# Hybrid transformer block: sparse, linear and cross attention, gated feed-forward

A Trainium2 kernel in Tile, and a series of changes to it. Each change is traced through the code, then its result is given.

The kernel normalises 512 tokens of width 2048, projects them, runs eight sparse-attention heads and gated linear-attention heads, adds cross attention to 256 memory rows, and ends with a gated feed-forward layer built from seven block products. Most fp32 matmul operands are split into a high and a low fp32r part, and `mm3` adds three matmuls into a PSUM bank for each product of such operands. Weights come in on the sync queue, while spills and rearranged stores go through DRAM tiles on the GpSimd queue. `Flows` steps Python generators, such as `nsa_head`, between the projections' matmuls, so it fixes the order in which the code writes the tiles of heads that overlap. Slots of tagged pools and dependencies traced between tile accesses order the engines, and `in_turn` adds an edge from a DMA to the latest matmul.

## The inputs

The reference program's inputs, by name, type and shape:

~~~text
x: float32 [1, 512, 2048]
mem: float32 [1, 256, 2048]
g_mix: float32 [1, 2048]
w_in: float32 [1, 2048, 5672]
b_nsa_gate: float32 [1, 24]
g_q: float32 [1, 128]
g_kc: float32 [1, 128]
g_ks: float32 [1, 128]
g_kw: float32 [1, 128]
pe_k: float32 [1, 32, 128]
pe_v: float32 [1, 32, 128]
w_ck1: float32 [1, 4096, 256]
w_ck2: float32 [1, 256, 128]
w_cv1: float32 [1, 4096, 256]
w_cv2: float32 [1, 256, 128]
g_nsa_out: float32 [1, 128]
w_gk2: float32 [1, 16, 512]
b_gk: float32 [1, 512]
g_gla_out: float32 [1, 256]
w_out: float32 [1, 2048, 2048]
g_cross: float32 [1, 2048]
g_mem: float32 [1, 2048]
w_cq: float32 [1, 2048, 512]
w_ck: float32 [1, 2048, 512]
w_cv: float32 [1, 2048, 512]
g_cq: float32 [1, 128]
g_ck: float32 [1, 128]
w_co: float32 [1, 512, 2048]
g_ffn: float32 [1, 2048]
w_gu: float32 [1, 2048, 11264]
w_down: float32 [1, 5632, 2048]
~~~

## The kernel

This version passes the check below. Parts that the changes do not touch are left out, as marked.

~~~python
import math
from contextlib import ExitStack
import numpy as np
import concourse.bass as bass
import concourse.tile as tile
from concourse import mybir
from concourse._compat import with_exitstack
F32 = mybir.dt.float32
F32R = mybir.dt.float32r
U32 = mybir.dt.uint32
AF = mybir.ActivationFunctionType
OP = mybir.AluOpType
AX = mybir.AxisListType
T = 512
D = 2048
KT = D // 128
MEM = 256
NT = T // 128
D_FF = 5632
NF = D_FF // 128
KP = KT // 2
NB = D_FF // 512
AHEAD = 150
EVICT = 170
NK = NF // 2
NH = 8
GH = 4
GATE_NORM = 16.0
EPS = 1e-6
HEAD_SCALE = 128.0 ** -0.5
LEVELS = (64, 32, 16, 8, 4, 2, 1)
UM = {s: (n // 5, 256 * (n % 5)) for n, s in enumerate(LEVELS)}
UM[0] = 1, 512
POFF = (0, 128, 384, 768)
PTB = 1
MIX_ORDER = (0, 1, 4, 5, 2, 3, 8, 9, 10, 11, 12, 6, 13, 14, 15, 7)
IN_ORDER = (1, 2, 8, 3, 9, 4, 10, 5, 11, 6, 12, 7, 13)
TOFF = (0, 512, 896, 1152)
W_SUM, W_NORM, W_LEVEL = 3, 2, 2
FIRST_SUM, LAST_SUM = 70, 576
WARM = 18
X_AT = ("KV", (5, 6, 9, 8, 4, 11, 0, 3, 2, 7)), ("KS", (15, 12, 13, 14)), ("q1", (1,)), ("on", (10,))
OC = "M", "M", "on", "KV"
SV = {}
_n = 0
for _name, _w in (("g_mix", 16), ("g_cross", 16), ("g_mem", 16), ("g_ffn", 16), ("g_q", 1), ("g_kc", 1),
                  ("g_ks", 1), ("g_kw", 1), ("g_nsa", 1), ("g_gla", 2), ("b_gk", 4), ("g_cq", 1), ("g_ck", 1),
                  ("b_gate", 24), ("pe_k", 32), ("pe_v", 32), ("eps", 1), ("one", 1), ("valid", 4)):
    SV[_name] = (_n, _n + _w)
    _n += _w
NSV = _n
@with_exitstack
def hybrid_block(ctx: ExitStack, tc: tile.TileContext, x_t, mem_t, sv, cmat, umask, w_a, w_r67, w_v, w_vg, w_v3,
                 w_vsw, w_gk2, w_c1, w_c2, w_out, w_cq, w_ck, w_cv, w_co, w_gu, w_down, y_t):
    nc = tc.nc
    V, S, G, PE = nc.vector, nc.scalar, nc.gpsimd, nc.tensor
    const = ctx.enter_context(tc.tile_pool(name="const", bufs=1))
    held = ExitStack()
    pool_b = held.enter_context(tc.tile_pool(name="sbb", bufs=1))
    first = ExitStack()
    pool = first.enter_context(tc.tile_pool(name="sba", bufs=1, side="right"))
    LATE = {"X", "P", "PH", "PL", "Q", "n", "e", "st", "ss", "sm", "mn", "cf"}
    dram = ctx.enter_context(tc.tile_pool(name="dram", bufs=8, space=bass.MemoryType.DRAM))
    psp = ctx.enter_context(tc.tile_pool(name="ps", bufs=1, space=bass.MemoryType.PSUM))
    def sb(shape, tag, bufs, dt=F32):
        return (pool_b if tag in LATE else pool).tile(shape, dt, name=tag, tag=tag, bufs=bufs)
    def small(tag, bufs):
        return sb([128, 32], tag, bufs)
    def triple(tag):
        return small(tag, 2)[:, :3 * NT].rearrange("p (a i) -> p a i", i=NT)
    for tag, n, bufs in (("wh", 1024, 3), ("wl", 1024, 3), ("KS", 544, 4), ("w", 1024, 4)):
        sb([128, n], tag, bufs, F32R if tag in ("wh", "wl") else F32)
    ones_r = pool.tile([128, 128], F32R, name="ones_r")
    for tag, bufs in (("KV", 12), ("on", 3), ("q1", 2), ("rs", 1)):
        sb([128, 512], tag, bufs)
    cm = pool.tile([128, 640], F32, name="cm")
    vc = pool.tile([96, 256], F32R, name="vc")
    sb([128, NT, 32], "pc", 1)
    sb([128, 512], "M", 4)
    sb([128, NT, 3, 32], "pc3", 1)
    def bank(tag):
        return psp.tile([128, 512], F32, name=tag, tag=tag, bufs={"mm": 3, "s": 2, "t": 2, "o": 1}[tag])
    BUFS = {"X": 32, "KV": 12, "M": 4, "Q": 4, "st": 6, "e": 2, "q1": 2, "n": 3, "on": 3, "rs": 1, "ss": 1}
    def row(tag, dt=F32):
        return sb([128, 512], tag, BUFS[tag], dt)
    last_mm = [None]
    def mm(*args, **kw):
        last_mm[0] = PE.matmul(*args, **kw)
    class Flows:
        def __init__(self):
            self.now, self.live, self.marks = 0, [], []
        def start(self, gen):
            f = [0, gen]
            self.live.append(f)
            self.step(f)
        def step(self, f):
            try:
                f[0] = self.now + next(f[1])
            except StopIteration:
                self.live.remove(f)
        def tick(self):
            self.now += 1
            while self.marks and self.marks[0][0] <= self.now:
                self.marks.pop(0)[1]()
            for f in list(self.live):
                if f[0] <= self.now:
                    self.step(f)
        def until(self, ready):
            while not ready():
                self.tick()
        def drain(self):
            self.until(lambda: not self.live)
    flows = Flows()
    td = [dram.tile([128, 2048], F32, name="td", tag="td", bufs=NK) for kp in range(NK)]
    def add_quarters(j, accumulate):
        dst = [td[i % NK][:, 1024 * (i // NK):1024 * (i // NK) + 1024] for i in (j, j - NK)]
        def go():
            if accumulate:
                i = G.dma_start(dst[0], dst[1] if j >= NK else w_down[1, j], accum_op=OP.add, max_dma_last_dim=2048)
            else:
                i = G.dma_start(dst[0], w_down[0 if j >= NK else 3, j % NK])
            tc.add_manual_dep(i.ins, last_mm[0].ins.name,
                              mybir.DependencyInfo(mybir.DependencyClass.Sync, mybir.DependencyReason.DATA),
                              reason="in its turn")
        return go
    gu0 = [dram.tile([128, 2048], F32, name="gu0", tag="gu0", bufs=KP) for kp in range(KP)]
    def add_block(kp, k):
        d = gu0[kp]
        def go():
# ... lines 130 to 135 left out
            tc.add_manual_dep(i.ins, last_mm[0].ins.name,
# ... lines 137 to 145 left out
    def behind(*instructions):
        stack = ExitStack()
        for i in instructions:
            stack.enter_context(tc.issue_after(i.ins))
        return stack
    def split(hi, lo, src, gain=None):
        if gain is None:
            last_split[:] = S.copy(hi, src), V.tensor_sub(lo, src, hi)
        else:
            S.activation(hi, src, AF.Copy, scale=gain)
            V.scalar_tensor_tensor(lo, src, gain, hi, op0=OP.mult, op1=OP.subtract)
    def split_row(src, gain=None, tag="X"):
        pair = row(tag, F32R), row(tag, F32R)
        split(*pair, src, gain)
        return pair
    class Weights:
        def __init__(self, src, cols, cut=1024, ahead=400, raws=(), step=1024):
            self.src, self.cols, self.cut, self.step, self.raws, self.parts = src, cols, cut, step, raws, []
            self.fetched = {}
            if ahead:
                with tc.high_priority(offset=ahead):
                    while len(self.parts) * cut < cols:
                        self.load()
        def pieces(self, p):
            a = p * self.cut
            n = min(self.cut, self.cols - a)
            return a, [slice(b, min(b + self.step, n)) for b in range(0, n, self.step)]
        def fetch(self, p, i=None):
            a, cs = self.pieces(p)
            if p not in self.fetched:
                self.fetched[p] = sb([128, 1280], *self.raws[p]) if self.raws else sb([128, 1024], "w", 4)
            for c in cs if i is None else cs[i:i + 1]:
                nc.sync.dma_start(self.fetched[p][:, c], self.src[:, a + c.start:a + c.stop])
# ... lines 179 to 187 left out
        def __call__(self, a, n):
            if a // self.cut == len(self.parts):
                self.load()
            hi, lo = self.parts[a // self.cut]
            c = a % self.cut
            return hi[:, c:c + n], lo[:, c:c + n]
    def mm3(ps, lhs, rhs, start, stop, again=False):
        mm(ps, lhs[0], rhs[0], start=start, stop=False, skip_group_check=again)
        mm(ps, lhs[0], rhs[1], start=False, stop=False, skip_group_check=again)
        mm(ps, lhs[1], rhs[0], start=False, stop=stop, skip_group_check=again)
    def part(pair, a, n):
        return pair[0][:, a:a + n], pair[1][:, a:a + n]
    def view(t, at, *dims):
        return bass.AP(tensor=t.tensor, offset=t.offset + at, ap=[list(t.ap[0])] + [list(d) for d in dims])
    def early(t, s):
        return view(t, 0, (2 * s, 128 // s), (256 + s, 2), (1, s))
    def late(t, s):
        return view(t, s, (2 * s, 128 // s), (256 - s, 2), (1, s))
    held_vecs = const.tile([128, 192], F32, name="vecs")
    vecs = held_vecs[:, :NSV]
    ident = const.tile([128, 128], F32, name="ident")
    gates = pool.tile([128, NT, 24], F32, name="gates")
    fold = pool.tile([128, 64], F32, name="fold")
    S.dma_start(vecs, sv)
    S.preload_act_table_set("natural_log_exp_and_others")
    dist, cdist = cm[:, 0:512], cm[:, 512:640]
    def vec(name, i=0, p=slice(0, 128)):
        a = SV[name][0] + i
        return vecs[p, a:a + 1]
    eps, one = vec("eps"), vec("one")
    ones = pool.tile([128, 64], F32, name="ones")
# ... lines 219 to 227 left out
    g_q, g_cq = gains[:, 0:1], gains[:, 1:2]
    def inv_rms(dst, src, n, tmp):
        S.activation(dst, src, AF.Ln, bias=eps, scale=1.0 / n)
        S.activation(dst, dst, AF.Exp, scale=-0.5)
        S.activation(tmp, dst, AF.Square)
        V.scalar_tensor_tensor(tmp, src, n * EPS, tmp, op0=OP.add, op1=OP.mult)
        V.tensor_scalar(tmp, tmp, -0.5 / n, 1.5, op0=OP.mult, op1=OP.add)
        V.tensor_mul(dst, dst, tmp)
    def column_sums(sq, cols=T, tag="n", ps="s", wait=1):
        hi, lo = row(tag, F32R)[:, :cols], row(tag, F32R)[:, :cols]
        split(hi, lo, sq)
        yield wait
        ps = bank(ps)[:, :cols]
        mm(ps, ones_r, hi, start=True, stop=False)
        mm(ps, ones_r, lo, start=False, stop=True)
        return ps
    def token_norm(ss, n, cols=T):
        rs = row("rs")[:, :cols]
        ps = yield from column_sums(ss, cols)
        inv_rms(rs, ps, n, row("n")[:, :cols])
        return rs
    def token_norm_col(ss, n, tiles, more=None):
# ... lines 250 to 256 left out
        rc = const.tile([128, 8], F32, name="rc", tag="rc", bufs=4)[:, :tiles]
        inv_rms(rc, ps[:, :tiles], n, const.tile([128, 32], F32, name="rt", tag="rt", bufs=1)[:, :tiles])
        return rc
    def head_norm(ps, rs, gain, dst, cols=T):
        q1 = row("q1")[:, :cols]
        if len(rs.shape) == 3:
# ... lines 263 to 275 left out
    def wide(dt=F32):
        return sb([128, 544], "KS", 4, dt)
    def project(w, src, cols=T, m=128):
        ps = bank("mm")
        for kt in range(len(src)):
            mm3(ps[:m, :cols], w(m * kt, m), src[kt], start=kt == 0, stop=kt == len(src) - 1)
            if kt % (2 * T // cols) == 1:
                flows.tick()
        return ps[:m, :cols]
    def natural(src, lhs, cols, n, before=None, after=None, tags=("mm", "mm", "o", "mm"), each=1):
# ... lines 286 to 300 left out
        return acc
    def natural_end(acc, a, b, r, dst):
        out = []
        for i, t in enumerate(acc):
# ... lines 305 to 314 left out
    def fetch_mem(kt):
        if kt % 2 == 0:
            mem_rows[kt] = row("st")
        c = MEM * (kt % 2)
        nc.sync.dma_start(mem_rows[kt - kt % 2][:, c:c + MEM], mem_t[:, MEM * kt:MEM * kt + MEM])
# ... lines 320 to 341 left out
    def mem_squares():
        with behind(*last_split):
            mem["ss"] = add_squares(mem["ss"])
    def mem_lhs(kt, i):
        if kt == len(mg):
            load_mem(kt)
        return part(mg[kt], 128 * i, 128)
    memkv = {}
    def keep(t, tag, bufs):
        d = dram.tile([128, 512], F32, name=tag, tag=tag, bufs=bufs)
        G.dma_start(d, t)
        return d
    def spill(t):
        d = dram.tile([128, 512], F32, name="spill")
        G.dma_start(d, t)
        return d
    def mem_norm():
        s = mem["ss"][:, :MEM]
        V.tensor_add(s, s, mem["ss"][:, MEM:])
        yield 4
        mem["col"] = token_norm_col(s, D, 2)
    def mem_values(acc):
        while "col" not in mem:
            yield 1
        for i, t in enumerate(natural_end(acc, 0, 512, mem["col"], lambda i: row("Q"))):
            memkv["v", i] = spill(t)
    def mem_keys(acc):
        while "col" not in mem:
            yield 1
        r = mem["col"]
        kn = sb([128, 64], "kn", 1)
        ssq, sc, tmp = [kn[:, 8 * i:8 * i + 8] for i in range(3)]
        for i in range(2):
            sq = row("n")
            S.activation(sq, acc[i], AF.Square, scale=r[:, i:i + 1])
            V.reduce_sum(ssq[:, 4 * i:4 * i + 4], sq.rearrange("p (h d) -> p h d", d=128), axis=AX.X)
        inv_rms(sc, ssq, 128, tmp)
        rows = []
        for i in range(2):
            V.tensor_scalar(sc[:, 4 * i:4 * i + 4], sc[:, 4 * i:4 * i + 4], r[:, i:i + 1], None, op0=OP.mult)
            t = row("Q")
            V.tensor_mul(t.rearrange("p (h d) -> p h d", d=128), acc[i].rearrange("p (h d) -> p h d", d=128),
                         sc[:, 4 * i:4 * i + 4, None].to_broadcast([128, 4, 128]))
            rows.append(t)
        yield 8
        for a in range(2):
            tp = bank("t")
            for h in range(2):
                for i in range(2):
                    c = MEM * h + 128 * i
                    PE.transpose(tp[:, c:c + 128], rows[i][:, 256 * a + 128 * h:256 * a + 128 * h + 128], ident)
            ck = row("Q")
            S.activation(ck, tp, AF.Copy, scale=vec("g_ck"))
            memkv["k", a] = spill(ck)
            yield 1
    acc_v = [bank("mm"), bank("o")]
    acc_k = [bank("t"), bank("t")]
    for kq in range(4):
        if kq:
            with tc.high_priority(offset=40):
                while len(mg) < 4 * kq + 4:
                    load_mem(len(mg))
        if kq % 2:
            wv, wk = [Weights(w[kq], 2048, ahead=0) for w in (w_cv, w_ck)]
        else:
            wv = Weights(w_cv[kq], 2048, ahead=0, raws=(("P", 2), ("P", 2)), step=1024 if kq else 512)
            wk = Weights(w_ck[kq], 2048, ahead=0, raws=(("PH", PTB), ("PL", PTB)), step=1024 if kq else 512)
        if kq:
            with tc.high_priority(offset=20):
                for n, w in enumerate((wv, wk, wv, wk)):
                    w.load()
                    if n == 1:
# ... lines 414 to 430 left out
    flows.start(mem_keys(acc_k))
    nc.sync.dma_start(ident, cmat[:, 0:128])
    nc.sync.dma_start(cm, cmat[:, 128:768])
    xg = []
    ss = row("ss")
    def load_x(kt):
        xr = row("st")
        with tc.high_priority(offset=100):
            nc.sync.dma_start(xr, x_t[:, kt, :])
        xg.append(split_row(xr, vec("g_mix", kt)))
        if kt == 0:
# ... lines 442 to 446 left out
    def x_ahead(kq):
        while len(xg) < min(4 * kq + 4, KT):
            load_x(len(xg))
        if kq == 3:
            flows.start(x_norm())
    def x_lhs(kt, i):
        return part(xg[kt], 128 * i, 128)
    norm = {}
    def x_norm():
        yield 8
        norm["row"] = yield from token_norm(ss, D)
        norm["col"] = token_norm_col(ss, D, NT)
# ... lines 459 to 467 left out
    turned = [0]
    def turn_values(rows, tag):
        for i in (2, 3):
            yield 2
            ps, t = bank(tag), row("KV")
            for k in range(2):
                mm(ps, flip_r, rows[i][k], start=k == 0, stop=k == 1)
            S.copy(t, ps)
            rows[i] = t
        turned[0] += 1
    def value_row(i):
        return row("KV") if i < 2 else (row("Q", F32R), row("Q", F32R))
    def half(t, a):
        return part(t, a, 256) if isinstance(t, tuple) else t[:, a:a + 256]
# ... lines 482 to 488 left out
    def in_tile(n):
        return project(Weights(w_a[n], 2048), xg)
# ... lines 491 to 714 left out
    def short_rows(n):
        us = []
        for kv in range(2):
            ps = in_tile(n + kv)
            u = row("KV")
            V.tensor_mul(u, ps, rs)
            us.append(u)
        return us
# ... lines 723 to 726 left out
    def finish(gen, name):
        yield from gen
        done.add(name)
# ... lines 730 to 742 left out
    def compressed_values(acc):
# ... lines 744 to 750 left out
        for kv in range(2):
            for m in range(2):
                mm(pv[:96, 128 * kv:128 * kv + 128], h3[:, m, 96 * kv:96 * kv + 96], c2[:, 1, m, :],
                   start=m == 0, stop=m == 1)
        S.copy(vc, pv[:96, :256])
        V.tensor_sub(vc[32:64], pv[32:64, :256], vc[32:64])
    us = short_rows(8)
    acc = bank("t")
    for b in range(2):
        for kv in range(2):
            pair = compress_blocks(us, "pe_k", 2 * b + kv)
            ps = in_tile(12 + 2 * b + kv)
            keys[b][kv] = (row("KV", F32R), row("KV", F32R)) if b else (wide(F32R), wide(F32R))
            flows.start(finish(head_norm(ps, rs, vec(("g_ks", "g_kw")[b]), part(keys[b][kv], 0 if b else 32, T)),
                               ("k", b, kv)))
            compress_unit(acc, 0, 2 * b + kv, pair)
    flows.start(finish(compressed_keys(acc), "kc"))
    def nsa_head(h, ps):
        kv = h // 4
        slope = 2.0 ** -(h + 1)
        qn = row("Q", F32R), row("Q", F32R)
        split(*qn, ps, g_q)
        sq = row("n")
        S.activation(sq, ps, AF.Square)
        yield W_SUM
        pn = bank("s")
        for i in range(NT):
            mm(pn[:, i:i + 1], sq[:, 128 * i:128 * i + 128], one, start=True, stop=True)
        qs = triple("qs")
        sc, sl, neg = qs[:, 0], qs[:, 1], qs[:, 2]
# ... lines 781 to 783 left out
        V.reciprocal(sl, sc)
        V.tensor_scalar(sl, sl, slope, None, op0=OP.mult)
        V.tensor_scalar(neg, sc, -1.0, None, op0=OP.mult)
        yield W_NORM
        while not {"kc", ("k", 0, kv), ("k", 1, kv)} <= done or h and ("s", h - 1) not in done:
            yield 1
        sm = triple("sm")
        mn = triple("mn")
        cf = triple("cf")
        def coefficients(b):
            V.reciprocal(cf[:, b, :], sm[:, b, :])
            V.tensor_mul(cf[:, b, :], cf[:, b, :], gates[:, :, 3 * h + b])
        pc, pc3 = sb([128, NT, 32], "pc", 1), sb([128, NT, 3, 32], "pc3", 1)
        def visible(i, s):
            V.scalar_tensor_tensor(pc[:, i], cdist[:, 32 * i:32 * i + 32], sl[:, i:i + 1], s, op0=OP.mult, op1=OP.add)
        def weigh_blocks():
            V.tensor_reduce(mn[:, 0, :], pc, axis=AX.X, op=OP.min)
            V.tensor_sub(pc, mn[:, 0, :][:, :, None].to_broadcast([128, NT, 32]), pc)
            V.tensor_mul(pc, pc, sc[:, :, None].to_broadcast([128, NT, 32]))
            S.activation(pc, pc, AF.Exp)
            V.reduce_sum(sm[:, 0, :], pc, axis=AX.X)
            coefficients(0)
            V.tensor_mul(pc3, pc[:, :, None, :].to_broadcast([128, NT, 3, 32]),
                         cf[:, 0, :][:, :, None, None].to_broadcast([128, NT, 3, 32]))
        ps_ = []
        def scale(b):
            coefficients(1 + b)
            for i in range(NT):
                n = 128 * (i + 1)
                pi = ps_[b][:, POFF[i]:POFF[i] + n]
                V.tensor_scalar(pi, pi, cf[:, 1 + b, i:i + 1], None, op0=OP.mult)
        for b in range(2):
            p = sb([128, 1280], "P", 2)
            ps_.append(p)
            for i in range(NT):
                n = 128 * (i + 1)
                pi = p[:, POFF[i]:POFF[i] + n]
                S.activation(pi, dist[:, 512 - n:], AF.Copy, scale=sl[:, i:i + 1])
                s = bank("s")
                q = part(qn, 128 * i, 128)
                c = 32 if b == 0 and i < 3 else 0
                mm3(s[:, :c + n], q, part(keys[b][kv], 0 if b or c else 32, c + n), start=True, stop=True)
                if c and i == 0:
                    mm3(s[:, 160:192], part(qn, 384, 128), part(keys[0][kv], 0, 32), start=True, stop=True)
                    visible(3, s[:, 160:192])
                if c:
                    visible(i, s[:, :32])
                s = s[:, c:c + n]
                m = mn[:, 1 + b, i:i + 1]
                V.tensor_tensor_reduce(pi, s, pi, scale=1.0, scalar=3e38, op0=OP.add, op1=OP.min, accum_out=m)
                V.tensor_mul(m, m, sc[:, i:i + 1])
                S.activation(pi, pi, AF.Exp, bias=m, scale=neg[:, i:i + 1], accum_out=sm[:, 1 + b, i:i + 1])
                yield 2 if h < NH - 1 else 1
            if b == 0:
                weigh_blocks()
            scale(b)
        done.add(("s", h))
        while "vc" not in done or h and ("a", h - 1) not in done:
            yield 1
        pct = bank("t")
        for i in range(NT):
            PE.transpose(pct[:96, 128 * i:128 * i + 128], pc3[:, i].rearrange("p r n -> p (r n)"), ident)
        pcs = row("e", F32R)[:96]
        S.copy(pcs, pct[:96])
        V.tensor_sub(pcs[64:], pct[64:96], pcs[64:])
        o = None
        for b in range(2):
            pt = sb([128, 1280], "PH", PTB, F32R), sb([128, 1280], "PL", PTB, F32R)
            def turn(j):
                n = 128 * (NT - j)
                tp = bank("t")
                for i in range(j, NT):
                    PE.transpose(tp[:, 128 * (i - j):128 * (i - j) + 128],
                                 ps_[b][:, POFF[i] + 128 * j:POFF[i] + 128 * j + 128], ident)
                split(*part(pt, TOFF[j], n), tp[:, :n])
            def weigh(j):
                n = 128 * (NT - j)
                mm3(o[:, 128 * j:], part(vsw[j], 256 * b + 128 * kv, 128), part(pt, TOFF[j], n),
                    start=False, stop=b == 1 and j == NT - 1)
            turn(0)
            yield 2
            if b == 0:
                o = bank("o")
                mm(o, vc[:, 128 * kv:128 * kv + 128], pcs, start=True, stop=False)
            for j in range(1, NT):
                turn(j)
                weigh(j - 1)
                yield 2
            weigh(NT - 1)
        done.add(("a", h))
        t = row("st" if h < 4 else "M")
        S.copy(t, o)
        sq = row("on")
        S.activation(sq, t, AF.Square)
        pn = yield from column_sums(sq, T, "on", "t", W_SUM)
        r = row("on")
        inv_rms(r, pn, 128, row("on"))
        V.scalar_tensor_tensor(t, t, vec("g_nsa"), r, op0=OP.mult, op1=OP.mult)
        mix[h] = spill(t) if h < 4 else t
    us = short_rows(10)
    flows.start(nsa_head(0, in_tile(16)))
# ... lines 885 to 888 left out
    vsw = natural_end(acc, 0, 512, rc, lambda i: (row("KV", F32R), row("KV", F32R)))
    flows.start(finish(compressed_values(acc_c), "vc"))
    def swish_gate(m, ps):
        t = row("st")
        G.dma_start(t, mix[8 + m])
        r1, e = row("q1"), row("st")
        V.tensor_mul(r1, ps, rs)
        S.activation(e, r1, AF.Exp, scale=-1.0)
        S.activation(e, e, AF.Ln, bias=one)
        S.activation(e, e, AF.Exp, scale=-1.0)
        V.tensor_mul(r1, r1, e)
        V.tensor_mul(t, t, r1)
        mix[8 + m] = spill(t) if m < 6 else t
    for n in IN_ORDER:
        ps = in_tile(16 + n)
# ... lines 904 to 923 left out
    for tag, ms in X_AT:
        for m in ms:
            xs[m] = wide()[:, :T] if tag == "KS" else row(tag)
            nc.sync.dma_start(xs[m], x_t[:, m, :])
    ss = row("ss")
    x1g = []
    for m in range(KT):
        ps = project(Weights(w_out[m], 2048), mixp)
        if m == 4:
            ckt, cv = [row("st") for _ in range(2)], [row("st") for _ in range(2)]
            for i in range(2):
                G.dma_start(ckt[i], memkv["k", i])
                G.dma_start(cv[i], memkv["v", i])
        if m == 8:
            ckp = sb([128, 1280], "P", 2, F32R), sb([128, 1280], "P", 2, F32R)
            for a in range(2):
                split(*part(ckp, 512 * a, 512), ckt[a])
        if m == 9:
            cvp = [split_row(t, tag="st") for t in cv]
        V.tensor_add(xs[m], ps, xs[m])
        if m == 0:
            S.activation(ss, xs[m], AF.Square)
        else:
            sq = row("n")
            S.activation(sq, xs[m], AF.Square)
            V.tensor_add(ss, ss, sq)
        x1g.append(split_row(xs[m], vec("g_cross", m)))
    oc = []
    rc = []
    def cross_norm(ss):
        yield 1
        r = token_norm_col(ss, D, NT)
        r2 = const.tile([128, 8], F32, name="rc", tag="rc", bufs=4)[:, :4]
        V.tensor_mul(r2, r, r)
        rc.extend((r, r2))
    def cross_head(h, ps):
        q = row("Q", F32R), row("Q", F32R)
        sq = row("n")
        S.activation(sq, ps, AF.Square)
        split(*q, ps, g_cq)
        yield 1 if h == 3 else 2
        pn = bank("t")
        for i in range(NT):
            mm(pn[:, i:i + 1], sq[:, 128 * i:128 * i + 128], one, start=True, stop=True)
        scores = [bank("s") for _ in range(2)]
        for a in range(2):
            for i in range(2):
                mm3(scores[a][:, MEM * i:MEM * i + MEM], part(q, 128 * (2 * a + i), 128), part(ckp, MEM * h, MEM),
                    start=True, stop=True)
        cf = triple("cf")
        sc, tmp, v = cf[:, 0], cf[:, 1], cf[:, 2]
        V.tensor_mul(v, pn[:, :NT], rc[1])
        inv_rms(sc, v, 128, tmp)
# ... lines 977 to 1015 left out
    def co_part(ps, m, hs):
        for h in hs:
            mm3(ps, co[m // 2](512 * (m % 2) + 128 * h, 128), oc[h], start=h == 0, stop=h == 3)
# ... lines 1019 to 1033 left out
    def open_pool(names, **side):
        p = ctx.enter_context(tc.tile_pool(name="s" + names[0], bufs=1, reuse_waits="tile", **side))
        for n in names:
            pools2[n] = p
            sb2(n)
    def sb2(tag, dt=F32):
        return pools2[tag].tile([128, COLS2.get(tag, 512)], dt, name=tag, tag=tag, bufs=BUFS2[tag])
    sb1 = sb2
    def quarters(t):
        return [t[:, 512 * i:512 * i + 512] for i in range(4)]
    def split_cols(raw, a, n):
        hi, lo = sb1("qh", F32R), sb1("ql", F32R)
        split(hi[:, :n], lo[:, :n], raw[:, a:a + n])
        return hi, lo
# ... lines 1048 to 1050 left out
    ssd = [dram.tile([128, 512], F32, name="ss", tag="ss", bufs=2) for _ in range(2)]
# ... lines 1052 to 1075 left out
    def factor(kp, a, i):
        return part(combos[kp][a > 1], 256 * (0, 1, 3, 4, 0, 1, 2)[a] + 128 * i, 128)
    def product(banks, kp, a, w, start, stop, again):
        for i in range(2):
            mm3(banks[i], factor(kp, a, i), w, start=start, stop=stop, again=again)
    def weights_a(kp):
        with tc.high_priority(offset=60):
            raw = sb([128, 1024], "w", 4)
            nc.sync.dma_start(raw[:, 0:512], w_gu[0, kp, :, 1536:2048])
            nc.sync.dma_start(raw[:, 512:1024], w_gu[0, kp, :, 0:512])
            hi, lo = sb([128, 1024], "wh", 3, F32R), sb([128, 1024], "wl", 3, F32R)
            split(hi, lo, raw)
        return part((hi, lo), 0, 512), part((hi, lo), 512, 512)
    b1, bp = [bank("t"), bank("t")], [bank("s"), bank("s")]
    wa = {}
    def unsummed(kp):
        for banks, a in ((b1, 0), (bp, 1)):
            product(banks, kp, a, wa[kp][a], kp == 0, kp == KP - 1, False)
# ... lines 1094 to 1105 left out
    for m in range(KT):
# ... lines 1107 to 1113 left out
        if m % 4 == 0:
            x2d.append(dram.tile([128, 2048], F32, name="x2", tag="x2", bufs=4))
# ... lines 1116 to 1142 left out
    def weights_2(n, kp):
        raw = sb1("raw")
        nc.sync.dma_start(raw[:, :1024], w_gu[n, kp, :, 0:1024])
        V.tensor_add(raw[:, 1024:1536], raw[:, 0:512], kept[kp])
        a = split_cols(raw, 0, 1024)
        b = split_cols(raw, 1024, 512)
        return part(a, 0, 512), part(b, 0, 512), part(a, 512, 512)
    def weights_b(kp):
        raw = sb1("raw")
        nc.sync.dma_start(raw[:, :1536], gu0[kp][:, 512:2048])
        b = split_cols(raw, 1024, 512)
        a = split_cols(raw, 0, 1024)
        return part(b, 0, 512), part(a, 0, 512), part(a, 512, 512)
    def weights_c(kp):
        raw = sb1("HR" if kp % 2 else "raw")
        nc.sync.dma_start(raw[:, 0:512], gu0[kp][:, 0:512])
        nc.sync.dma_start(raw[:, 512:1024], w_gu[0, kp, :, 512:1024])
        a = split_cols(raw, 0, 1024)
        return part(a, 0, 512), part(a, 512, 512)
    PHASE_1 = (4, 0, 5, 3)
    PHASE_2 = (1, 2, 6)
    def phase(load, banks, plan, middle, last, fresh, ahead, extra, fence=(), between=None):
        ws = {}
        def weights(kp):
            with tc.high_priority(offset=AHEAD if kp > 1 else ahead), behind(*(fence if kp == 2 else ())):
                ws[kp] = load(kp)
# ... lines 1169 to 1171 left out
        weights(1)
        head = [(p, kp) for p in range(len(plan)) for kp in range(2)]
        for p, kp in sorted(head, key=lambda h: h[1]) if between else head:
            product(banks[p], kp, plan[p], ws[kp][p], fresh and kp == 0, False, not fresh)
        for kp in range(2, KP):
            weights(kp)
            for p in last if kp == KP - 1 else middle:
                product(banks[p], kp, plan[p], ws[kp][p], False, kp == KP - 1, not fresh)
            for go in extra.get(kp, ()):
                go()
    GRP = [range(g, min(g + 2, NB)) for g in range(0, NB, 2)]
    hd = [dram.tile([7 * 128, 512 * len(g)], F32, name="h", tag=f"h{g[0]}", bufs=1) for g in GRP]
    PIECE = 2, 3, 1, 0, 5, 4, 6
    def in_turn(dst, src):
        i = G.dma_start(dst, src)
        tc.add_manual_dep(i.ins, last_mm[0].ins.name,
                          mybir.DependencyInfo(mybir.DependencyClass.Sync, mybir.DependencyReason.DATA),
                          reason="in its turn")
    def put_h(n, p, src, groups):
        d = hd[n // 2].rearrange("(x r) c -> r x c", r=32)
        x = src.shape[1] // 128
        for a in groups:
            c = 512 * (n % 2) + 128 * a
            in_turn(d[:, 4 * p:4 * p + x, c:c + 128],
                    src[32 * a:32 * a + 32].rearrange("r (x c) -> r x c", c=128))
    def turn(h, n):
        t = None
        def begin():
            nonlocal t
            t = sb1("T2")
            for i, x in enumerate(quarters(h)):
                V.transpose(view(t, 1024 * (i < 2) + i % 2, (64, 2), (128, 8), (2, 32)), x)
            ey, oy, ex, ox = quarters(t)
            bx, ay, by = quarters(h)[:3]
            V.tensor_sub(bx, ex, ey)
            V.tensor_sub(ey, ey, oy)
            V.tensor_sub(ay, ey, ex)
            V.tensor_add(by, ox, ay)
        def put(k):
            put_h(n, *((4, h[:, :1536]) if k < 4 else (0, t)), (k % 4,))
        steps = {3: [begin]}
        for k, kp in enumerate(TURN_LAST if n == NB - 1 else TURN):
            steps.setdefault(kp, []).append(lambda k=k: put(k))
        return steps
    TURN, TURN_LAST = (4, 4, 5, 5, 6, 7, 8, 8), (4, 5, 6, 7, 14, 18, 23, 25)
    x2r = dram.tile([T, D], F32, name="x2r", tag="x2r", bufs=1)
    def turn_x2(i):
        g, c = i // 2, 256 * (i % 2)
        t = None
        def begin():
            nonlocal t
            t = sb2("HR")
            in_turn(t.rearrange("p (m c) -> p m c", m=4),
                    x2d[g].rearrange("p (m c) -> p m c", m=4)[:, :, c:c + 256])
        def go():
            nonlocal t
            x, t = t, sb2("HR")
            for k in range(2):
                V.transpose(view(t, 64 * k, (32, 2), (128, 8), (1, 32)), x[:, 512 * k:512 * k + 512])
        def put(a):
            in_turn(x2r[c:c + 256, 512 * g + 128 * a:512 * g + 128 * a + 128].rearrange("(x r) c -> r x c", r=32),
                    t[32 * a:32 * a + 32].rearrange("r (x c) -> r x c", c=128))
        return {3: [begin], 5: [go], 6: [lambda: put(0), lambda: put(1)], 7: [lambda: put(2), lambda: put(3)]}
    rc2 = None
    hs = None
    def norm_2():
        nonlocal rc2
        ss = quarters(hs)[2:]
        for t, d in zip(ss, ssd):
# ... lines 1241 to 1243 left out
        n2 = const.tile([128, 8], F32, name="rc", tag="rc", bufs=4)[:, :NT]
# ... lines 1245 to 1247 left out
    for n in range(NB):
# ... lines 1249 to 1251 left out
            def evict_unsummed():
                with tc.high_priority(offset=EVICT), behind(*last_split):
                    for i in range(2):
                        fa = S.copy(u[i], b1[i])
                    for i in range(2):
                        fv = V.tensor_add(c11[i], u[i], bp[i])
                b3.extend((bank("t"), bank("t")))
                return fa, fv
            def last_sums(kp):
                def go():
                    with behind(*last_split):
                        sums(kp)()
                return go
# ... lines 1265 to 1289 left out
        if n:
            extra = turn(hs, n - 1)
        if n == 0:
            phase(weights_c, (b2, b3), (2, 6), (0, 1), (0, 1), False, AHEAD, {}, (fv,))
        else:
            phase(lambda kp: weights_2(n, kp), (b1, b2, b3), PHASE_2, (1, 0, 2), (0, 1, 2), False, AHEAD, extra,
                  (fa, fv))
        if n:
            hs = sb2("H")
        g1, g2 = quarters(hs)[:2], quarters(hs)[2:]
        with tc.high_priority(offset=EVICT):
            for i in range(2):
                fa = S.activation(g1[i], c11[i], AF.Silu, scale=rc2[0][:, i:i + 1])
            for i in range(2):
                V.tensor_add(g2[i], u[i], b2[i])
# ... lines 1305 to 1307 left out
        for i in range(2):
            S.activation(g2[i], g2[i], AF.Silu, scale=rc2[0][:, 2 + i:3 + i])
        for i in range(2):
            V.scalar_tensor_tensor(g1[i], u[i], rc2[1][:, i:i + 1], g1[i], op0=OP.mult, op1=OP.mult)
# ... lines 1312 to 1315 left out
    STEPS = ((6,), (0, 3), (4, 5), (1, 2))
    quad = [(i, j) for i in range(2) for j in range(2)]
    groups, dw = {}, {}
    todo, raws = [(s, g) for s in range(4) for g in range(len(GRP))], {}
    def tiles_of(i):
        step, g = todo[i]
        n = 512 * len(GRP[g])
        return g, n, [STEPS[step][r:r + 1024 // n] for r in range(0, len(STEPS[step]), 1024 // n)]
    def fetch_h(i, r):
        g, n, tiles = tiles_of(i)
        if r < len(tiles):
            raws[i, r] = sb2("HR")
            for k, a in enumerate(tiles[r]):
                p = 128 * PIECE[a]
                dst, src = raws[i, r][:, n * k:n * k + n], hd[g][p:p + 128]
                if i < 7 and g < len(GRP) - 1:
                    nc.sync.dma_start(dst, src)
                else:
                    in_turn(dst, src)
    def split_h(i, r):
        g, n, tiles = tiles_of(i)
        if r < len(tiles):
            hi, lo = sb2("PB", F32R), sb2("PB", F32R)
            b = n * len(tiles[r]) // 512
            with behind(last_mm[0]):
                split(*[view(t, 0, (64, 4 * b), (256 * b, 2), (1, 64)) for t in (hi, lo)],
                      view(raws[i, r], 0, (128, 4 * b), (64, 2), (1, 64)))
            for k, a in enumerate(tiles[r]):
                groups[a, g] = (hi, lo), 256 * k, 256 * b
    FETCH = ({1: (6, 0), 2: (6, 1), 12: (5, 0), 16: (7, 0), 20: (7, 1)},
             {1: (2, 0), 3: (2, 1), 5: (3, 0), 7: (3, 1), 9: (4, 0), 11: (4, 1), 13: (5, 0), 15: (6, 0), 17: (6, 1),
              19: (7, 0), 21: (7, 1)})
    SPLIT = ({3: (6, 0), 4: (6, 1), 14: (5, 0), 18: (7, 0)},
             {0: (1, 1), 2: (2, 0), 4: (2, 1), 6: (3, 0), 8: (3, 1), 10: (4, 0), 12: (4, 1), 14: (5, 0), 16: (6, 0),
              18: (6, 1), 20: (7, 0)})
    def move_h(step, kp):
        for plan_, go in ((SPLIT, split_h), (FETCH, fetch_h)):
            i, r = plan_[step > 0].get(kp, (99, 0))
            if i + 6 * step < len(todo):
                go(i + 6 * step, r)
    def load_w(step, kp):
        with tc.high_priority(offset=AHEAD):
            raw = sb1("raw")
            x, y = raw[:, :1024], raw[:, 1024:]
            if step == 0:
                nc.sync.dma_start(x, w_down[3, kp])
                nc.sync.dma_start(y, w_down[3, kp + 1])
            elif step == 1:
                nc.sync.dma_start(x, w_down[0, kp])
                nc.sync.dma_start(y, w_down[1, kp])
            elif step == 2:
                nc.sync.dma_start(raw, td[kp])
                x, y = y, x
            else:
                nc.sync.dma_start(x, w_down[2, kp])
                nc.sync.dma_start(y, td[kp][:, 1024:])
            w = [split_cols(raw, 0, 1024)]
            if step % 2:
# ... lines 1374 to 1381 left out
    def down_product(step, r, kp, which):
        pair, c, odd = groups[STEPS[step][r], kp // 4]
        c += odd * (kp % 2) + 256 * (kp // 2 % 2)
        fresh = (step, r) != (2, 0)
        for x in which:
            i, j = quad[x]
            mm3(banks[r][x], part(pair, c + 128 * i, 128), part(dw[step, kp][r], 512 * j, 512),
                start=fresh and kp == 0, stop=kp == NK - 1, again=not fresh)
    res = {}
    x2_rows = {}
    def new_res(a, b):
        if a:
            return quarters(sb1("T2"))
        return [sb2("C" if b else "PA") for _ in range(4)]
    def load_rows(a, b, x):
        if a > b:
            if x == 0:
                res[a, b] = new_res(a, b)
            t = res[a, b][x]
        else:
            t = x2_rows[a, b, x] = sb2("PA")
        i, j = quad[x]
        in_turn(t, x2r[128 * (2 * a + i):128 * (2 * a + i) + 128, 1024 * b + 512 * j:1024 * b + 512 * j + 512])
    def add_rows(a, b, x):
        V.tensor_add(res[a, b][x], res[a, b][x], x2_rows[a, b, x])
    ROWS = ({}, {5: (0, 1, 0), 7: (0, 1, 1), 9: (0, 1, 2), 11: (0, 1, 3)},
            {2: (0, 0, 0), 3: (0, 0, 1), 4: (0, 0, 2), 5: (0, 0, 3), 7: (1, 1, 0), 8: (1, 1, 1), 9: (1, 1, 2),
             10: (1, 1, 3), 12: (1, 0, 0), 14: (1, 0, 1), 16: (1, 0, 2), 18: (1, 0, 3)}, {})
    SUMS = ({}, {9: (0, 1, 0), 11: (0, 1, 1), 13: (0, 1, 2), 15: (0, 1, 3)},
            {6: (0, 0, 0), 7: (0, 0, 1), 8: (0, 0, 2), 9: (0, 0, 3), 11: (1, 1, 0), 12: (1, 1, 1), 13: (1, 1, 2),
             14: (1, 1, 3)}, {})
    def store(x, a, b):
        i, j = quad[x]
        c = 1024 * b + 512 * j
        nc.sync.dma_start(y_t[2 * a + i, :, c:c + 512], res[a, b][x])
    def gather(op, a, b, src, x, last=False):
        op(res[a, b][x], res[a, b][x], src[x])
        if last:
            store(x, a, b)
    def gather_all(*steps):
        for s in steps:
            for x in range(4):
                gather(*s[:4], x, *s[4:])
    ADD, SUB = V.tensor_add, V.tensor_sub
    def COPY(t, _, b):
        S.copy(t, b)
    SETS = ("mm", "o", "t", "t"), ("s", "s", "mm", "mm")
# ... lines 1429 to 1480 left out
_OUT = (4, 128, 2048)
def _a_tiles(w):
    k, n = w.shape
    return np.ascontiguousarray(w.reshape(k // 128, 128, n // 128, 128).transpose(2, 1, 0, 3)).reshape(
        n // 128, 128, k)
def _b_group(w):
    return np.ascontiguousarray(w.reshape(4, 4, 128, w.shape[1]).transpose(0, 2, 1, 3)).reshape(4, 128, -1)
# ... lines 1488 to 1529 left out
    def col(v):
        return v.reshape(-1, 128).T
    sv = np.zeros((128, NSV), f)
    def put(name, v):
        s = SV[name]
        sv[:, s[0]:s[1]] = v
# ... lines 1536 to 1545 left out
    def c1(w):
        return np.ascontiguousarray(w.reshape(4, 8, 128, 256).transpose(0, 2, 1, 3)).reshape(4, 128, 2048)
    def c2(w):
        return w.reshape(2, 128, 128).transpose(1, 0, 2)
# ... lines 1550 to 1569 left out
def kernel(**inputs):
# ... lines 1571 to 1574 left out
    args = [nc.dram_tensor(k, v.shape, mybir.dt.from_np(v.dtype), kind="ExternalInput").ap()
            for k, v in arrays.items()]
    args.append(nc.dram_tensor("out_0_dram", _OUT, F32, kind="ExternalOutput").ap())
# ... lines 1578 to 1583 left out
~~~

## The check

Each version is built for the chip and then run in the instruction-level simulator with its race detector on. The run must end, and the outputs must be finite and agree with the reference within bounds. A version can fail by a data race (a PSUM bank conflict among them), a semaphore race, a deadlock, NaN or inf, wrong values, a read of memory that it has not written, or a refusal by the build. The simulator fills memory that was never written with NaN and refuses most reads of bytes that still belong to an earlier tile. Tile gives a tile its slot at its first write; tiles of one tag take their slots in the order in which the code first writes them, while other ready work may be reordered; a deadlock over slots is found when the kernel is built.

## Change 1, to the kernel above

~~~diff
--- before.py
+++ after.py
@@ -1327,11 +1327,7 @@
             raws[i, r] = sb2("HR")
             for k, a in enumerate(tiles[r]):
                 p = 128 * PIECE[a]
-                dst, src = raws[i, r][:, n * k:n * k + n], hd[g][p:p + 128]
-                if i < 7 and g < len(GRP) - 1:
-                    nc.sync.dma_start(dst, src)
-                else:
-                    in_turn(dst, src)
+                nc.sync.dma_start(raws[i, r][:, n * k:n * k + n], hd[g][p:p + 128])
     def split_h(i, r):
         g, n, tiles = tiles_of(i)
         if r < len(tiles):
~~~

The change makes `fetch_h` issue every load of `hd` on the sync queue, dropping the `in_turn` path that used the other queue and a dependency on `last_mm[0]`. Two things are to be checked: whether every load of `hd[g]` still waits for the `put_h` writes of the rows it reads, and whether a load waiting for an `HR` slot never blocks work that frees that slot.

`put_h` stores into `hd[n // 2]` and `fetch_h` loads `hd[g][p:p + 128]`. Both are accesses to one tracked DRAM tile, so the overlap of rows and columns, with the stores earlier in the code, gives the load its read-after-write edge, and it waits for the stores' completion on whichever queue it is issued. The edge that `in_turn` added led to `last_mm[0]`, a matmul, which never touches `hd`. The calls keep their places in the code: the load of the last group's piece 6 is entry 12 of `FETCH`, and `TURN_LAST` stores its rows at 4, 5, 6 and 7.

`turn_x2` reads `x` while it writes `t`, both of tag `HR`, so the tag has at least two slots. The tables leave at most two tiles fetched and unsplit: `(6, 0)` and `(6, 1)` at 1 and 2, split at 3 and 4. Later each tile is split before the next fetch, and `move_h` runs `SPLIT` first. The slot that a load in the tables wants is therefore freed by a split earlier in the code. A waiting load holds no slot, and ready weight loads on the sync queue, raised by `tc.high_priority(offset=AHEAD)`, may be placed ahead of it.

Verdict: it passes the check.

Result: the version passed the check.

## Change 2, to the kernel above

~~~diff
--- before.py
+++ after.py
@@ -383,17 +383,15 @@
             V.tensor_mul(t.rearrange("p (h d) -> p h d", d=128), acc[i].rearrange("p (h d) -> p h d", d=128),
                          sc[:, 4 * i:4 * i + 4, None].to_broadcast([128, 4, 128]))
             rows.append(t)
-        yield 8
-        for a in range(2):
-            tp = bank("t")
-            for h in range(2):
-                for i in range(2):
-                    c = MEM * h + 128 * i
-                    PE.transpose(tp[:, c:c + 128], rows[i][:, 256 * a + 128 * h:256 * a + 128 * h + 128], ident)
-            ck = row("Q")
-            S.activation(ck, tp, AF.Copy, scale=vec("g_ck"))
-            memkv["k", a] = spill(ck)
-            yield 1
+        yield 2
+        for i, t in enumerate(rows):
+            z = row("Q")
+            V.transpose(view(z, 0, (32, 4), (128, 4), (1, 32)), t)
+            d = memkv["k", i] = dram.tile([128, 512], F32, name="ck", tag="ck", bufs=2)
+            for a in range(4):
+                G.dma_start(d[:, 128 * a:128 * a + 128].rearrange("(c s) x -> s c x", s=32),
+                            z[32 * a:32 * a + 32].rearrange("s (c x) -> s c x", x=128))
+            yield 2
     acc_v = [bank("mm"), bank("o")]
     acc_k = [bank("t"), bank("t")]
     for kq in range(4):
~~~

The change replaces the tensor-engine transposes in `mem_keys` with vector-engine block transposes, and stores the keys per memory tile through four rearranged DMAs. Two things are to be checked: whether the four DMAs from each `z` write all of `memkv["k", i]` in the intended order, and whether the layout and `g_ck` scale of `memkv["k", i]` match what the split into `ckp` reads.

In row tile i, column 128h + 32c + s holds dimension 32c + s of head h. `V.transpose` turns each 32 by 32 block and, through the output view `(32, 4), (128, 4), (1, 32)`, puts it at column 128c + 32h of `z`. The DMA for quadrant a then writes rows 32c + s of columns 128a to 128a + 127. Four quadrants cover all 512 columns and 128 rows once, so `memkv["k", i]` is fully written. Its rows are head dimensions, and its columns run over token block a, head h, then 32 tokens of memory tile i.

The reader is untouched: `split(*part(ckp, 512 * a, 512), ckt[a])` copies the columns straight into `ckp`, and `cross_head` takes `part(ckp, MEM * h, MEM)` as the 256 memory tokens of head h. For head 0 these are columns 0 to 255 of `memkv["k", 0]`: token blocks 0 and 1, 32 tokens from each of four heads. The queries of head 0 are multiplied with keys of heads 1 to 3, and 192 of its own keys are missing.

The removed activation was also where `vec("g_ck")` scaled the keys, and the split passes no gain. The layout alone already makes most cross-attention scores, and so the output, wrong.

Verdict: it gives wrong values.

Result: the version gave wrong values.

~~~text
output 0 (1, 512, 2048): relative error 1.379e+00 (under 2e-2 is asked for); farthest at (0, 268, 553): -142.3053741455078 for 170.69720458984375
~~~

## Change 3, to the kernel above

~~~diff
--- before.py
+++ after.py
@@ -77,7 +77,7 @@
     vc = pool.tile([96, 256], F32R, name="vc")
     sb([128, NT, 32], "pc", 1)
     sb([128, 512], "M", 4)
-    sb([128, NT, 3, 32], "pc3", 1)
+    sb([128, 256], "pw", 1)
     def bank(tag):
         return psp.tile([128, 512], F32, name=tag, tag=tag, bufs={"mm": 3, "s": 2, "t": 2, "o": 1}[tag])
     BUFS = {"X": 32, "KV": 12, "M": 4, "Q": 4, "st": 6, "e": 2, "q1": 2, "n": 3, "on": 3, "rs": 1, "ss": 1}
@@ -383,17 +383,15 @@
             V.tensor_mul(t.rearrange("p (h d) -> p h d", d=128), acc[i].rearrange("p (h d) -> p h d", d=128),
                          sc[:, 4 * i:4 * i + 4, None].to_broadcast([128, 4, 128]))
             rows.append(t)
-        yield 8
-        for a in range(2):
-            tp = bank("t")
-            for h in range(2):
-                for i in range(2):
-                    c = MEM * h + 128 * i
-                    PE.transpose(tp[:, c:c + 128], rows[i][:, 256 * a + 128 * h:256 * a + 128 * h + 128], ident)
-            ck = row("Q")
-            S.activation(ck, tp, AF.Copy, scale=vec("g_ck"))
-            memkv["k", a] = spill(ck)
-            yield 1
+        yield 2
+        for i, t in enumerate(rows):
+            z = row("Q")
+            V.transpose(view(z, 0, (32, 4), (128, 4), (1, 32)), t)
+            d = memkv["k", i] = dram.tile([128, 512], F32, name="ck", tag="ck", bufs=2)
+            for a in range(4):
+                G.dma_start(d[:, 128 * a:128 * a + 128].rearrange("(c s) x -> s c x", s=32),
+                            z[32 * a:32 * a + 32].rearrange("s (c x) -> s c x", x=128))
+            yield 2
     acc_v = [bank("mm"), bank("o")]
     acc_k = [bank("t"), bank("t")]
     for kq in range(4):
@@ -793,18 +791,27 @@
         def coefficients(b):
             V.reciprocal(cf[:, b, :], sm[:, b, :])
             V.tensor_mul(cf[:, b, :], cf[:, b, :], gates[:, :, 3 * h + b])
-        pc, pc3 = sb([128, NT, 32], "pc", 1), sb([128, NT, 3, 32], "pc3", 1)
+        pc, pw = sb([128, NT, 32], "pc", 1), sb([128, 256], "pw", 1)
+        blocks = None
         def visible(i, s):
             V.scalar_tensor_tensor(pc[:, i], cdist[:, 32 * i:32 * i + 32], sl[:, i:i + 1], s, op0=OP.mult, op1=OP.add)
         def weigh_blocks():
+            nonlocal blocks
             V.tensor_reduce(mn[:, 0, :], pc, axis=AX.X, op=OP.min)
             V.tensor_sub(pc, mn[:, 0, :][:, :, None].to_broadcast([128, NT, 32]), pc)
             V.tensor_mul(pc, pc, sc[:, :, None].to_broadcast([128, NT, 32]))
             S.activation(pc, pc, AF.Exp)
             V.reduce_sum(sm[:, 0, :], pc, axis=AX.X)
             coefficients(0)
-            V.tensor_mul(pc3, pc[:, :, None, :].to_broadcast([128, NT, 3, 32]),
-                         cf[:, 0, :][:, :, None, None].to_broadcast([128, NT, 3, 32]))
+            V.tensor_mul(pw[:, :128].rearrange("p (i n) -> p i n", n=32), pc,
+                         cf[:, 0, :][:, :, None].to_broadcast([128, NT, 32]))
+            V.transpose(pw[:, 128:], pw[:, :128])
+            d = dram.tile([128, 128], F32, name="pw", tag="pw", bufs=2)
+            G.dma_start(d, pw[:, 128:])
+            blocks = row("e")[:96]
+            for c in range(3):
+                G.dma_start(blocks[32 * c:32 * c + 32].rearrange("n (a x) -> n a x", x=128),
+                            d.rearrange("(a n) x -> n a x", n=32))
         ps_ = []
         def scale(b):
             coefficients(1 + b)
@@ -840,13 +847,14 @@
         done.add(("s", h))
         while "vc" not in done or h and ("a", h - 1) not in done:
             yield 1
-        pct = bank("t")
-        for i in range(NT):
-            PE.transpose(pct[:96, 128 * i:128 * i + 128], pc3[:, i].rearrange("p r n -> p (r n)"), ident)
-        pcs = row("e", F32R)[:96]
-        S.copy(pcs, pct[:96])
-        V.tensor_sub(pcs[64:], pct[64:96], pcs[64:])
         o = None
+        def weigh_compressed():
+            pcs = row("e", F32R)[:96]
+            new, old = [[view(t[a:], 0, *dims) for a in (0, 64)] for t, dims in
+                        ((pcs, ((32, 4), (128, 4), (1, 32))), (blocks, ((128, 4), (32, 4), (1, 32))))]
+            S.copy(new[0], old[0])
+            V.tensor_sub(new[1], old[1], new[1])
+            mm(o, vc[:, 128 * kv:128 * kv + 128], pcs, start=False, stop=False)
         for b in range(2):
             pt = sb([128, 1280], "PH", PTB, F32R), sb([128, 1280], "PL", PTB, F32R)
             def turn(j):
@@ -859,12 +867,13 @@
             def weigh(j):
                 n = 128 * (NT - j)
                 mm3(o[:, 128 * j:], part(vsw[j], 256 * b + 128 * kv, 128), part(pt, TOFF[j], n),
-                    start=False, stop=b == 1 and j == NT - 1)
+                    start=b == 0 and j == 0, stop=b == 1 and j == NT - 1)
             turn(0)
             yield 2
             if b == 0:
                 o = bank("o")
-                mm(o, vc[:, 128 * kv:128 * kv + 128], pcs, start=True, stop=False)
+            else:
+                weigh_compressed()
             for j in range(1, NT):
                 turn(j)
                 weigh(j - 1)
@@ -936,8 +945,11 @@
                 G.dma_start(cv[i], memkv["v", i])
         if m == 8:
             ckp = sb([128, 1280], "P", 2, F32R), sb([128, 1280], "P", 2, F32R)
-            for a in range(2):
-                split(*part(ckp, 512 * a, 512), ckt[a])
+            for i in range(2):
+                z = row("e")
+                S.activation(view(z, 0, (32, 4), (128, 4), (1, 32)), view(ckt[i], 0, (128, 4), (32, 4), (1, 32)),
+                             AF.Copy, scale=vec("g_ck"))
+                split(*[view(t, 128 * i, (256, 4), (1, 128)) for t in ckp], z.rearrange("p (h n) -> p h n", n=128))
         if m == 9:
             cvp = [split_row(t, tag="st") for t in cv]
         V.tensor_add(xs[m], ps, xs[m])
~~~

The change moves the transposes of the memory keys and compressed-block weights to the vector engine and DMA, and adds the compressed product to `o` later. Two things are to be checked: whether `blocks` and `pcs` of overlapping heads can always get their slots in the two-buffer tag `e`, and whether `weigh(0)` starts all columns of `o` before `weigh_compressed` accumulates.

`BUFS` gives tag `e` two slots, and each head now takes two tiles of it: `blocks = row("e")[:96]`, first written by a DMA, and `pcs = row("e", F32R)[:96]`, first written by `S.copy(new[0], old[0])`. Let head h run `done.add(("s", h))` at tick T while head h+1 polls for it. Head h+1 scores four tiles with `yield 2` after each and calls `weigh_blocks()` at T+8. Head h yields 2 five times before `weigh_compressed()`: after `turn(0)`, after three more turns, and after the second pass's `turn(0)`. That is T+10; waiting for `"vc"` only adds to it.

The tag's order is thus `blocks` of h, `blocks` of h+1, `pcs` of h. The first two hold both slots. `blocks` of h is released only after the copy and `V.tensor_sub` that write `pcs` of h. `blocks` of h+1 is released only after its own copy, whose `pcs` stands behind `pcs` of h in the tag.

`weigh(0)` covers `o[:, 0:]`, 512 columns, with `start=b == 0 and j == 0`, in the pass before `weigh_compressed`, so the sum is begun properly. The circle in `e` stays closed: no slot comes free for `pcs` of h.

Verdict: it deadlocks.

Result: the version deadlocked.

~~~text
DeadlockException: Deadlock detected!
Tile KV_7050 (needed by I-7051, InstDMACopy from kernel.py::936) is waiting for a slot of tag 'KV' (without tag= or offset=, a tile's tag is its name) of pool 'sba' (bufs=12); all of that tag's slots are held by KV_3264, KV_3265, KV_3389, KV_3390, KV_4206, KV_4207, KV_4210, KV_4211, KV_4214, KV_4215, KV_4218, KV_4219.
Tile KS_6966 (needed by I-6967, InstDMACopy from kernel.py::929) is waiting for a slot of tag 'KS' (without tag= or offset=, a tile's tag is its name) of pool 'sba' (bufs=4); all of that tag's slots are held by KS_2967, KS_2968, KS_3139, KS_3140.
Tile e_4959 (needed by I-4960, InstTensorCopy from kernel.py::855) is waiting for a slot of tag 'e' (without tag= or offset=, a tile's tag is its name) of pool 'sbb' (bufs=2); all of that tag's slots are held by e_4591, e_4928.
[cut]
~~~

## Change 4, to the kernel above

~~~diff
--- before.py
+++ after.py
@@ -77,7 +77,7 @@
     vc = pool.tile([96, 256], F32R, name="vc")
     sb([128, NT, 32], "pc", 1)
     sb([128, 512], "M", 4)
-    sb([128, NT, 3, 32], "pc3", 1)
+    sb([128, 256], "pw", 1)
     def bank(tag):
         return psp.tile([128, 512], F32, name=tag, tag=tag, bufs={"mm": 3, "s": 2, "t": 2, "o": 1}[tag])
     BUFS = {"X": 32, "KV": 12, "M": 4, "Q": 4, "st": 6, "e": 2, "q1": 2, "n": 3, "on": 3, "rs": 1, "ss": 1}
@@ -383,17 +383,15 @@
             V.tensor_mul(t.rearrange("p (h d) -> p h d", d=128), acc[i].rearrange("p (h d) -> p h d", d=128),
                          sc[:, 4 * i:4 * i + 4, None].to_broadcast([128, 4, 128]))
             rows.append(t)
-        yield 8
-        for a in range(2):
-            tp = bank("t")
-            for h in range(2):
-                for i in range(2):
-                    c = MEM * h + 128 * i
-                    PE.transpose(tp[:, c:c + 128], rows[i][:, 256 * a + 128 * h:256 * a + 128 * h + 128], ident)
-            ck = row("Q")
-            S.activation(ck, tp, AF.Copy, scale=vec("g_ck"))
-            memkv["k", a] = spill(ck)
-            yield 1
+        yield 2
+        for i, t in enumerate(rows):
+            z = row("Q")
+            V.transpose(view(z, 0, (32, 4), (128, 4), (1, 32)), t)
+            d = memkv["k", i] = dram.tile([128, 512], F32, name="ck", tag="ck", bufs=2)
+            for a in range(4):
+                G.dma_start(d[:, 128 * a:128 * a + 128].rearrange("(c s) x -> s c x", s=32),
+                            z[32 * a:32 * a + 32].rearrange("s (c x) -> s c x", x=128))
+            yield 2
     acc_v = [bank("mm"), bank("o")]
     acc_k = [bank("t"), bank("t")]
     for kq in range(4):
@@ -793,18 +791,27 @@
         def coefficients(b):
             V.reciprocal(cf[:, b, :], sm[:, b, :])
             V.tensor_mul(cf[:, b, :], cf[:, b, :], gates[:, :, 3 * h + b])
-        pc, pc3 = sb([128, NT, 32], "pc", 1), sb([128, NT, 3, 32], "pc3", 1)
+        pc, pw = sb([128, NT, 32], "pc", 1), sb([128, 256], "pw", 1)
+        blocks = None
         def visible(i, s):
             V.scalar_tensor_tensor(pc[:, i], cdist[:, 32 * i:32 * i + 32], sl[:, i:i + 1], s, op0=OP.mult, op1=OP.add)
         def weigh_blocks():
+            nonlocal blocks
             V.tensor_reduce(mn[:, 0, :], pc, axis=AX.X, op=OP.min)
             V.tensor_sub(pc, mn[:, 0, :][:, :, None].to_broadcast([128, NT, 32]), pc)
             V.tensor_mul(pc, pc, sc[:, :, None].to_broadcast([128, NT, 32]))
             S.activation(pc, pc, AF.Exp)
             V.reduce_sum(sm[:, 0, :], pc, axis=AX.X)
             coefficients(0)
-            V.tensor_mul(pc3, pc[:, :, None, :].to_broadcast([128, NT, 3, 32]),
-                         cf[:, 0, :][:, :, None, None].to_broadcast([128, NT, 3, 32]))
+            V.tensor_mul(pw[:, :128].rearrange("p (i n) -> p i n", n=32), pc,
+                         cf[:, 0, :][:, :, None].to_broadcast([128, NT, 32]))
+            V.transpose(pw[:, 128:], pw[:, :128])
+            d = dram.tile([128, 128], F32, name="pw", tag="pw", bufs=2)
+            G.dma_start(d, pw[:, 128:])
+            blocks = row("e")[:96]
+            for c in range(3):
+                G.dma_start(blocks[32 * c:32 * c + 32].rearrange("n (a x) -> n a x", x=128),
+                            d.rearrange("(a n) x -> n a x", n=32))
         ps_ = []
         def scale(b):
             coefficients(1 + b)
@@ -840,13 +847,14 @@
         done.add(("s", h))
         while "vc" not in done or h and ("a", h - 1) not in done:
             yield 1
-        pct = bank("t")
-        for i in range(NT):
-            PE.transpose(pct[:96, 128 * i:128 * i + 128], pc3[:, i].rearrange("p r n -> p (r n)"), ident)
-        pcs = row("e", F32R)[:96]
-        S.copy(pcs, pct[:96])
-        V.tensor_sub(pcs[64:], pct[64:96], pcs[64:])
         o = None
+        def weigh_compressed():
+            pcs = row("q1", F32R)[:96]
+            new, old = [[view(t[a:], 0, *dims) for a in (0, 64)] for t, dims in
+                        ((pcs, ((32, 4), (128, 4), (1, 32))), (blocks, ((128, 4), (32, 4), (1, 32))))]
+            S.copy(new[0], old[0])
+            V.tensor_sub(new[1], old[1], new[1])
+            mm(o, vc[:, 128 * kv:128 * kv + 128], pcs, start=False, stop=False)
         for b in range(2):
             pt = sb([128, 1280], "PH", PTB, F32R), sb([128, 1280], "PL", PTB, F32R)
             def turn(j):
@@ -864,7 +872,8 @@
             yield 2
             if b == 0:
                 o = bank("o")
-                mm(o, vc[:, 128 * kv:128 * kv + 128], pcs, start=True, stop=False)
+            else:
+                weigh_compressed()
             for j in range(1, NT):
                 turn(j)
                 weigh(j - 1)
@@ -936,8 +945,11 @@
                 G.dma_start(cv[i], memkv["v", i])
         if m == 8:
             ckp = sb([128, 1280], "P", 2, F32R), sb([128, 1280], "P", 2, F32R)
-            for a in range(2):
-                split(*part(ckp, 512 * a, 512), ckt[a])
+            for i in range(2):
+                z = row("e")
+                S.activation(view(z, 0, (32, 4), (128, 4), (1, 32)), view(ckt[i], 0, (128, 4), (32, 4), (1, 32)),
+                             AF.Copy, scale=vec("g_ck"))
+                split(*[view(t, 128 * i, (256, 4), (1, 128)) for t in ckp], z.rearrange("p (h n) -> p h n", n=128))
         if m == 9:
             cvp = [split_row(t, tag="st") for t in cv]
         V.tensor_add(xs[m], ps, xs[m])
~~~

The change transposes the memory keys and compressed-block weights by vector engine and DMA, takes `pcs` from `q1`, and moves the compressed product to the second pass. Two things are to be checked: whether the first matmul into each new `o` carries a start flag covering all its columns, and whether `blocks` in `e` and `pcs` in `q1` get slots without a circular wait.

Each head takes `o = bank("o")`, and the tag has one bank. The removed line `mm(o, vc[:, 128 * kv:128 * kv + 128], pcs, start=True, stop=False)` was the head's only matmul into it with a start flag. Now the first is `weigh(0)` of the first pass, and `weigh` still passes `start=False`; `weigh_compressed` does too. Of the 8 × 3 + 1 = 25 matmuls into `o`, none starts it.

The Trainium skill's PSUM page states that a matmul without `first_mm` accumulates onto the old data wherever the written bit is set. That bank was used before, since `acc_v` and the default `tags` of `natural` take tag `o`. So the first `mm` of `weigh(0)`, over all 512 columns, must read bytes that still belong to the earlier tile of `o`. A chip would add the stale sums into the head's output.

In tag `e` a head holds only `blocks`, and `weigh_compressed` releases it while asking for nothing more of `e`. `pcs` comes from `q1`, whose `r1` tiles in `swish_gate` are released by its own multiplies. The slots close no circle, so the missing start flag is reached, and the simulator refuses that read.

Verdict: it reads memory that it has not written, or goes out of bounds.

Result: the version read memory that it had not written, or went out of bounds.

~~~text
RuntimeError: Attempt to read data for psum tensor o_4317 (id: 123) accessed memory that's potentially conflicting with
  - o_3681 (line 82, id: 108)
~~~

## Change 5, to the kernel above

~~~diff
--- before.py
+++ after.py
@@ -77,7 +77,7 @@
     vc = pool.tile([96, 256], F32R, name="vc")
     sb([128, NT, 32], "pc", 1)
     sb([128, 512], "M", 4)
-    sb([128, NT, 3, 32], "pc3", 1)
+    sb([128, 256], "pw", 1)
     def bank(tag):
         return psp.tile([128, 512], F32, name=tag, tag=tag, bufs={"mm": 3, "s": 2, "t": 2, "o": 1}[tag])
     BUFS = {"X": 32, "KV": 12, "M": 4, "Q": 4, "st": 6, "e": 2, "q1": 2, "n": 3, "on": 3, "rs": 1, "ss": 1}
@@ -383,17 +383,15 @@
             V.tensor_mul(t.rearrange("p (h d) -> p h d", d=128), acc[i].rearrange("p (h d) -> p h d", d=128),
                          sc[:, 4 * i:4 * i + 4, None].to_broadcast([128, 4, 128]))
             rows.append(t)
-        yield 8
-        for a in range(2):
-            tp = bank("t")
-            for h in range(2):
-                for i in range(2):
-                    c = MEM * h + 128 * i
-                    PE.transpose(tp[:, c:c + 128], rows[i][:, 256 * a + 128 * h:256 * a + 128 * h + 128], ident)
-            ck = row("Q")
-            S.activation(ck, tp, AF.Copy, scale=vec("g_ck"))
-            memkv["k", a] = spill(ck)
-            yield 1
+        yield 2
+        for i, t in enumerate(rows):
+            z = row("Q")
+            V.transpose(view(z, 0, (32, 4), (128, 4), (1, 32)), t)
+            d = memkv["k", i] = dram.tile([128, 512], F32, name="ck", tag="ck", bufs=2)
+            for a in range(4):
+                G.dma_start(d[:, 128 * a:128 * a + 128].rearrange("(c s) x -> s c x", s=32),
+                            z[32 * a:32 * a + 32].rearrange("s (c x) -> s c x", x=128))
+            yield 2
     acc_v = [bank("mm"), bank("o")]
     acc_k = [bank("t"), bank("t")]
     for kq in range(4):
@@ -793,18 +791,27 @@
         def coefficients(b):
             V.reciprocal(cf[:, b, :], sm[:, b, :])
             V.tensor_mul(cf[:, b, :], cf[:, b, :], gates[:, :, 3 * h + b])
-        pc, pc3 = sb([128, NT, 32], "pc", 1), sb([128, NT, 3, 32], "pc3", 1)
+        pc, pw = sb([128, NT, 32], "pc", 1), sb([128, 256], "pw", 1)
+        blocks = None
         def visible(i, s):
             V.scalar_tensor_tensor(pc[:, i], cdist[:, 32 * i:32 * i + 32], sl[:, i:i + 1], s, op0=OP.mult, op1=OP.add)
         def weigh_blocks():
+            nonlocal blocks
             V.tensor_reduce(mn[:, 0, :], pc, axis=AX.X, op=OP.min)
             V.tensor_sub(pc, mn[:, 0, :][:, :, None].to_broadcast([128, NT, 32]), pc)
             V.tensor_mul(pc, pc, sc[:, :, None].to_broadcast([128, NT, 32]))
             S.activation(pc, pc, AF.Exp)
             V.reduce_sum(sm[:, 0, :], pc, axis=AX.X)
             coefficients(0)
-            V.tensor_mul(pc3, pc[:, :, None, :].to_broadcast([128, NT, 3, 32]),
-                         cf[:, 0, :][:, :, None, None].to_broadcast([128, NT, 3, 32]))
+            V.tensor_mul(pw[:, :128].rearrange("p (i n) -> p i n", n=32), pc,
+                         cf[:, 0, :][:, :, None].to_broadcast([128, NT, 32]))
+            V.transpose(pw[:, 128:], pw[:, :128])
+            d = dram.tile([128, 128], F32, name="pw", tag="pw", bufs=2)
+            G.dma_start(d, pw[:, 128:])
+            blocks = row("e")[:96]
+            for c in range(3):
+                G.dma_start(blocks[32 * c:32 * c + 32].rearrange("n (a x) -> n a x", x=128),
+                            d.rearrange("(a n) x -> n a x", n=32))
         ps_ = []
         def scale(b):
             coefficients(1 + b)
@@ -840,13 +847,14 @@
         done.add(("s", h))
         while "vc" not in done or h and ("a", h - 1) not in done:
             yield 1
-        pct = bank("t")
-        for i in range(NT):
-            PE.transpose(pct[:96, 128 * i:128 * i + 128], pc3[:, i].rearrange("p r n -> p (r n)"), ident)
-        pcs = row("e", F32R)[:96]
-        S.copy(pcs, pct[:96])
-        V.tensor_sub(pcs[64:], pct[64:96], pcs[64:])
         o = None
+        def weigh_compressed():
+            pcs = row("q1", F32R)[:96]
+            new, old = [[view(t[a:], 0, *dims) for a in (0, 64)] for t, dims in
+                        ((pcs, ((32, 4), (128, 4), (1, 32))), (blocks, ((128, 4), (32, 4), (1, 32))))]
+            S.copy(new[0], old[0])
+            V.tensor_sub(new[1], old[1], new[1])
+            mm(o, vc[:, 128 * kv:128 * kv + 128], pcs, start=False, stop=False)
         for b in range(2):
             pt = sb([128, 1280], "PH", PTB, F32R), sb([128, 1280], "PL", PTB, F32R)
             def turn(j):
@@ -859,12 +867,13 @@
             def weigh(j):
                 n = 128 * (NT - j)
                 mm3(o[:, 128 * j:], part(vsw[j], 256 * b + 128 * kv, 128), part(pt, TOFF[j], n),
-                    start=False, stop=b == 1 and j == NT - 1)
+                    start=b == 0 and j == 0, stop=b == 1 and j == NT - 1)
             turn(0)
             yield 2
             if b == 0:
                 o = bank("o")
-                mm(o, vc[:, 128 * kv:128 * kv + 128], pcs, start=True, stop=False)
+            else:
+                weigh_compressed()
             for j in range(1, NT):
                 turn(j)
                 weigh(j - 1)
~~~

The change transposes the memory keys and compressed-block weights by vector engine and DMA, takes `pcs` from `q1`, and starts `o` in `weigh(0)`. Two things are to be checked: whether `weigh(0)` starts every column of `o` before `weigh_compressed` adds to it, and whether the layout and scale of `memkv["k", i]` match what the `ckp` split at `m == 8` expects.

In the first pass `o = bank("o")` is followed by `turn(1)` and `weigh(0)`. With j = 0 that call covers `o[:, 0:]`, all 512 columns, and `start=b == 0 and j == 0` is true, so its first `mm` starts the whole bank. `weigh_compressed()` runs only in the second pass and adds over the same columns with `start=False`. The two views in it put column 128a + 32i + x of `blocks` at 128i + 32a + x of `pcs`, which is token order, so the compressed term is right.

The keys are stored differently now. `V.transpose` and the four DMAs put head h, token 32a + x of memory tile i at column 128a + 32h + x of `memkv["k", i]`. At `m == 8`, `split(*part(ckp, 512 * a, 512), ckt[a])` copies these columns unchanged, and `cross_head` reads `part(ckp, MEM * h, MEM)` as 256 tokens of one head.

Head 1, for example, gets columns 256 to 511 of `ckt[0]`: token blocks 2 and 3, 32 tokens from each of four heads. Only 64 of these 256 columns belong to head 1. The removed `S.activation(ck, tp, AF.Copy, scale=vec("g_ck"))` also leaves the keys without their gain. The cross-attention scores are therefore wrong for every token, and the output with them.

Verdict: it gives wrong values.

Result: the version gave wrong values.

~~~text
output 0 (1, 512, 2048): relative error 1.379e+00 (under 2e-2 is asked for); farthest at (0, 268, 553): -142.30538940429688 for 170.69720458984375
~~~
